# A change to a kernel

A Trainium2 kernel in raw Bass. Each change is traced through the code before it is run; then its result is given, and at the end why.

## The inputs

From the reference program:

~~~python
D_MODEL = 1024
BATCH = 1
SEQ = 256
DEPTH = 2
N_MIXERS = 2
SB_HEADS = 16
SB_HEAD_DIM = D_MODEL // SB_HEADS
SB_BLOCK = 128
RET_HEADS = 4
RET_QK_DIM = D_MODEL // RET_HEADS
RET_V_DIM = 2 * D_MODEL // RET_HEADS
RET_CHUNK = 128
ROPE_BASE = 10000.0
MLP_HIDDEN = 4 * D_MODEL
RMS_EPS = 1e-6
GN_EPS = 1e-6
N_SB_LAYERS = (DEPTH + N_MIXERS - 1) // N_MIXERS
N_RET_LAYERS = DEPTH // N_MIXERS
F32 = jnp.float32
N_A_LAYERS = DEPTH // 2
N_B_LAYERS = DEPTH - N_A_LAYERS
EPS = 1e-6
NEG_INF = -1e30
ROPE_THETA = 10000.0
GLA_HEADS = 4
GLA_DK = D_MODEL // (2 * GLA_HEADS)
GLA_DV = D_MODEL // GLA_HEADS
GLA_GATE_RANK = 16
GLA_TAU = 16.0
GLA_CHUNK = 64
GLA_IN = 2 * GLA_HEADS * GLA_DK + 2 * GLA_HEADS * GLA_DV + GLA_GATE_RANK
NSA_HEADS = 16
NSA_KV_HEADS = 4
NSA_GROUP = NSA_HEADS // NSA_KV_HEADS
NSA_HEAD_DIM = D_MODEL // NSA_HEADS
CMP_BLOCK = 32
CMP_STRIDE = 16
CMP_HIDDEN = 4 * NSA_HEAD_DIM
SEL_BLOCK = 64
SEL_TOPK = 16
WINDOW = 512
NSA_QCHUNK = 32
FFN_DIM = 2816
def setup_inputs(seed=0):
    out = dict(first_inputs(seed))
    for name, value in second_inputs(seed + 1).items():
        if name != "x":
            out[name + "_2"] = value
    return out
def setup_inputs(seed=0):
    import zlib
    import numpy as np
    out = dict(_drawn_inputs(seed))
    spreads = {}
    factors = {'norm_ffn_2': 3.129,
     'gla_norm_2': 4.837,
     'kv_norm_2': 8.0,
     'cmp_pe_k_2': 64.0,
     'cmp_pe_v_2': 64.0,
     'ffn_conv_b_2': 3.095,
     'norm_final_2': 8.678}
    for name, (base, spread) in spreads.items():
        noise = np.random.default_rng([zlib.crc32(name.encode()), seed]).standard_normal(out[name].shape)
        drawn = base * np.exp(spread * noise) if base else spread * noise
        out[name] = __import__('jax').numpy.asarray(drawn.astype(out[name].dtype))
    for name, factor in factors.items():
        out[name] = (out[name] * factor).astype(out[name].dtype)
    return out
~~~

## The kernel

This version passes the check below. Parts that the changes do not touch are left out, as marked.

~~~python
import numpy as np
import concourse.bass as bass
from concourse import mybir
F32 = mybir.dt.float32
F32R = mybir.dt.float32r
I32 = mybir.dt.int32
ALU = mybir.AluOpType
ACT = mybir.ActivationFunctionType
AX = mybir.AxisListType
T = 256
D = 1024
P = 128
TT = T // P
KT = D // P
PIECE = 2048
RING = 3
EPS = 1e-6
# ... lines 18 to 32 left out
S_ID = S_ALPHA + 512
# ... lines 34 to 45 left out
G_SB = 0
G_MLP = (16, 80)
G_RET = 48
G_GLA = 112
G_FFN = (128, 179)
G_NSA = 161
G_END = 212
ARENA = 17408
def build(nc, ws, small, narrow, tables, decay, rows, x_in, out):
    from contextlib import ExitStack
    ctx = ExitStack()
    with ctx:
        def sb(name, shape, dt=F32):
            return ctx.enter_context(nc.sbuf_tensor(name, shape, dt))
        def sem(name):
            return ctx.enter_context(nc.semaphore(name))
        ring = sb("ring", [P, RING, PIECE])
        w_hi, w_lo = sb("w_hi", [P, RING, PIECE], F32R), sb("w_lo", [P, RING, PIECE], F32R)
        h = sb("h", [P, TT, D])
        x_hi, x_lo = sb("x_hi", [P, KT, T], F32R), sb("x_lo", [P, KT, T], F32R)
        y_hi, y_lo = sb("y_hi", [P, 12, T], F32R), sb("y_lo", [P, 12, T], F32R)
# ... lines 67 to 71 left out
        power = sb("power", [P, 16])
        arena = sb("arena", [P, ARENA])
        ps = ctx.enter_context(nc.psum_tensor("ps", [P, 8, 512], F32))
        ident = sm[:, S_ID:S_ID + P]
        ssq, msq, rstd = stat[:, 0:2], stat[:, 2:4], stat[:, 4:6]
# ... lines 77 to 79 left out
        def region(at, *dims):
            n = int(np.prod(dims))
            assert at + n <= ARENA, (at, n)
            v = arena[:, at:at + n]
            if len(dims) == 2:
                v = v.rearrange("p (a b) -> p a b", b=dims[1])
            if len(dims) == 3:
                v = v.rearrange("p (a b c) -> p a b c", b=dims[1], c=dims[2])
            return v
# ... lines 89 to 101 left out
        gl_v, gl_r = region(2048, TT, D), region(4096, TT, D)
        gl_c, gl_x, gl_l = region(6144, 4, T), region(7168, 4, T), region(8192, 4, T)
        gl_w = [region(9216 + 1024 * j, 4, T) for j in range(8)]
        gl_a = [region(8192, 4, P), region(8192 + 512, 4, P)]
        gl_nat = region(9216, TT, 16)
        gl_across = gl_x[:, 0:2, :].rearrange("p a (b c) -> p (a b) c", c=P)
        gl_low = gl_l[0:16, 0, :]
# ... lines 109 to 115 stand in the diff
        ns_gate = region(7104, TT, 48)
        ns_m = region(7200, 2, 2, 2)
        ns_l = region(7208, 2, 2, 2)
        ns_f = region(7216, 2, 2, 2)
        ns_cm, ns_cl = region(7232, TT, 16), region(7264, TT, 16)
        ns_vbd = region(7296, 2, 8, 64)
        ns_kd = region(8320, 2, NSA_KV, T)
        ns_v = region(10368, TT, 512)
        ns_q, ns_qr = region(11392, KT, T), region(13440, KT, T)
        ns_k, ns_t1 = region(15488, 2, 2, T), region(16512, 2, T)
        ns_p = region(15488, 2, 2, 384)
        ns_cs, ns_cp = region(15488, TT, 16, CMP), region(16000, 4, P)
# ... lines 128 to 134 stand in the diff
        done = sem("piece_done")
        n_ready = sem("narrow_split")
        ss_ready, ms_ready, rstd_ready = sem("sumsq_ready"), sem("meansq_ready"), sem("rstd_ready")
        xs_ready, xt_done = sem("xs_ready"), sem("norm_transposed")
        xT_hi, xT_lo = sem("xT_hi"), sem("xT_lo")
        h_ready = sem("h_ready")
        pow_ready = sem("power_ready")
        act_step, dve_step = sem("act_step"), sem("dve_step")
        stored = sem("stored")
        class Evac:
            def __init__(self, name):
                self.freed = sem(name + "_unit_freed")
# ... lines 147 to 150 left out
        class Hidden:
# ... lines 152 to 155 left out
            def down(self, c):
                return self.g0 + 4 if c == 0 else self.g0 + 4 + self.dn + (c - 1) * (2 + self.dn) + \
                    (2 if c < self.chunks - 1 else 0)
# ... lines 159 to 171 left out
            def each(self):
# ... lines 173 to 175 left out
        H_AT = [0, 4, 8, 12, 16, 18, 22, 26, 30, 34]
# ... lines 177 to 180 left out
        sbz, sbc, sbe, sbl, sbm = sem("sb_z"), sem("sb_clipped"), sem("sb_exp"), sem("sb_log"), sem("sb_softplus")
        sbs, sbt, sbx, sba, sbo, sbv = (sem("sb_masked"), sem("sb_summed"), sem("sb_weights"), sem("sb_wmasked"),
                                        sem("sb_out"), sem("sb_out_copied"))
        mlp_s = [(sem(f"mlp{i}_freed"), sem(f"mlp{i}_hidden"), sem(f"mlp{i}_hi"), sem(f"mlp{i}_square")) for i in range(2)]
        y_h = sem("sb_out_hi")
        ffn_s = [(sem(f"ffn{i}_freed"), sem(f"ffn{i}_hidden"), sem(f"ffn{i}_base"), sem(f"ffn{i}_tap"),
                  sem(f"ffn{i}_silu"), sem(f"ffn{i}_product"), sem(f"ffn{i}_hi")) for i in range(2)]
        rt_qk, rt_sc, rt_dec, rt_o, rt_of, rt_ms, rt_rs, rt_yr, rt_tr, rt_ya, rt_yd = (
            sem("ret_qk"), sem("ret_scores"), sem("ret_decayed"), sem("ret_o"), sem("ret_o_free"),
            sem("ret_var"), sem("ret_rstd"), sem("ret_y"), sem("ret_transposed"), sem("ret_yT_hi"), sem("ret_yT_lo"))
        gl_pj, gl_x_r, gl_e, gl_lg, gl_df, gl_ex, gl_wr, gl_lv, gl_cp, gl_o, gl_s, gl_m, gl_p, gl_yr, gl_tr, gl_ya, gl_yd, gl_rg = (
            sem("gla_small_proj"), sem("gla_logit"), sem("gla_exp"), sem("gla_log"), sem("gla_diff"), sem("gla_decay"),
            sem("gla_w"), sem("gla_level"), sem("gla_level_copied"), sem("gla_o"), sem("gla_sumsq"), sem("gla_meansq"),
            sem("gla_rstd"), sem("gla_y"), sem("gla_transposed"), sem("gla_yT_hi"), sem("gla_yT_lo"), sem("gla_gate"))
        gl_sl, gl_nt, ns_xf, ns_xhr = sem("gla_silu"), sem("gla_natural"), sem("nsa_blocks_f32"), sem("nsa_blocks_hi")
        ns_pj, ns_xr, ns_hd, ns_sq, ns_u1, ns_th, ns_hr, ns_kv, ns_kcr, ns_vr, ns_qrr = (
            sem("nsa_small_proj"), sem("nsa_blocks"), sem("nsa_hidden"), sem("nsa_square"), sem("nsa_inner"),
            sem("nsa_tanh"), sem("nsa_gelu"), sem("nsa_cmp_kv"), sem("nsa_kc"), sem("nsa_vbd"), sem("nsa_roped"))
        ns_kdr, ns_cq, ns_ci, ns_ce, ns_cpr, ns_ct, ns_cc = (
            sem("nsa_kd"), sem("nsa_cmp_scores"), sem("nsa_cmp_shifted"), sem("nsa_cmp_exp"), sem("nsa_cmp_p"),
            sem("nsa_cmp_pT"), sem("nsa_cmp_pT_copied"))
        ns_qk, ns_add, ns_mx, ns_ex, ns_co, ns_pr, ns_tp, ns_tc, ns_o, ns_oc, ns_ot, ns_oa, ns_od = (
            sem("nsa_scores"), sem("nsa_masked"), sem("nsa_max"), sem("nsa_exp"), sem("nsa_coef"), sem("nsa_p"),
            sem("nsa_pT"), sem("nsa_pT_copied"), sem("nsa_o"), sem("nsa_o_copied"), sem("nsa_oT"),
            sem("nsa_oT_hi"), sem("nsa_oT_lo"))
# ... lines 206 to 212 stand in the diff
                src = ws[g] if turn is None else ws[bass.ds(turn * RING + g, 1), :, :].rearrange("a p n -> p (a n)")
                sp.dma_start(ring[:, g % RING, :], src).then_inc(weights_in[g % RING], 16)
            for g in range(RING):
                stream(g)
            turns = (G_END - RING) // RING
            with sp.Fori(0, turns) as turn:
                for g in range(RING, 2 * RING):
# ... lines 220 to 222 left out
            for t in range(TT):
                sp.wait_ge(xs_ready, 2 * len(XS_OF) + t + 1)
                sp.dma_start(out[t * P:(t + 1) * P, :], xs[:, t, :]).then_inc(stored, 16)
            sp.wait_ge(stored, 16 * TT)
        @block.gpsimd
        def _(pool):
            gp = nc.gpsimd
# ... lines 230 to 237 stand in the diff
                    r = gp.affine_select(out=d, in_=d, compare_op=ALU.is_gt, fill=0.0, base=0,
                                         pattern=[[0, 2], [1, P]], channel_multiplier=-1)
                return r
# ... lines 241 to 252 left out
            for u in range(8):
# ... lines 254 to 258 left out
                gp.tensor_tensor(v[:, 1, :], b[:, 0:T], a[:, T:2 * T], ALU.add).then_inc(rt_qk, 1)
            pool.wait_ge(rt_ms, 1)
            gp.tensor_tensor(rs8, ms8, power[:, 0:8], ALU.pow).then_inc(rt_rs, 1)
# ... lines 262 to 265 left out
            for t in range(TT):
                pool.wait_ge(gl_sl, t + 1)
                gp.tensor_tensor(gl_r[:, t, :], gl_r[:, t, :], rowg[:, :], ALU.mult).then_inc(gl_rg, 1)
            pool.wait_ge(gl_m, 1)
            gp.tensor_tensor(rs8, ms8, power[:, 0:8], ALU.pow).then_inc(gl_p, 1)
            norm_power(6)
            def ffn(n):
                freed, ready, base, tap, sl, pr, hh = ffn_s[n]
                st = ffn_h[n]
                def up(c, turn):
                    for u in (2 * c, 2 * c + 1):
# ... lines 277 to 281 left out
                        gp.tensor_tensor(y_lo[:, i, :], prod[:, u % 2, :], y_hi[:, i, :].bitcast(F32), ALU.subtract)\
                          .then_inc(ready, 1)
                st.run(pool, up, lambda c, turn: None)
            ffn(0)
            norm_power(7)
# ... lines 287 to 293 stand in the diff
            norm_power(8)
            ffn(1)
            norm_power(9)
        @block.tensor
        def _(pe):
            mm = nc.tensor.matmul
            def norm(n):
                for t in range(TT):
                    if n in XS_OF:
                        pe.wait_ge(xs_ready, 2 * XS_OF[n] + t + 1)
                    for k in range(KT):
                        r = nc.tensor.transpose(ps[:, 4 + k // 2, (k % 2) * T + t * P:(k % 2) * T + (t + 1) * P],
                                                xs[:, t, k * P:(k + 1) * P], ident)
                        if t == 1 and k % 2 == 1:
                            r.then_inc(xt_done, 1)
# ... lines 309 to 311 left out
            def split(g, turn=None, each=0):
                pe.wait_ge(lo_ready, plus(g + 1, turn, each))
            def mm3(o, lh, ll, rh, rl, start, stop):
                mm(o, lh, rh, start=start, stop=False, skip_group_check=True)
                mm(o, lh, rl, start=False, stop=False, skip_group_check=True)
                return mm(o, ll, rh, start=False, stop=stop, skip_group_check=True)
            def transposed(g, u, freed, first=None, turn=None, each=0, units=0):
# ... lines 319 to 329 left out
                r.then_inc(done, 1)
            def natural(g, u, freed):
                for e in range(2):
                    split(g + e)
                    s = (g + e) % RING
                    for t in range(TT):
                        if e == 0 and u + t >= 3:
                            pe.wait_ge(freed, u + t - 2)
                        for k in range(4):
                            x = 4 * e + k
                            r = mm3(ps[:, bank(u + t), :], x_hi[:, x, t * P:(t + 1) * P], x_lo[:, x, t * P:(t + 1) * P],
                                    w_hi[:, s, k * 512:(k + 1) * 512], w_lo[:, s, k * 512:(k + 1) * 512],
                                    x == 0, x == KT - 1)
                    r.then_inc(done, 1)
# ... lines 344 to 354 stand in the diff
                    for i in range(2):
                        transposed(st.up(c) + i, 2 * c + i, freed, first=n if c + i == 0 else None,
                                   turn=turn, each=st.each, units=6)
                def down(c, turn):
                    pe.wait_ge(ready, plus(2 * c + 2, turn, 6))
                    for i in range(st.dn):
                        accumulate(st.down(c) + i, (4 * (c % 3) + 2 * i, 4 * (c % 3) + 2 * i + 1), c == 0 and i == 0,
                                   c == st.chunks - 1 and i == st.dn - 1, turn, st.each)
                st.run(pe, up, down)
            def transpose_pair(b, src, g):
                for k in range(2):
                    for t in range(TT):
# ... lines 367 to 373 stand in the diff
            for c in range(2):
                natural(G_SB + 8 + 2 * c, 8 + 2 * c, sb_u.freed)
            ntri, none = tab[:, C_NTRI:C_NTRI + P], tab[:, C_NONE:C_NONE + P]
# ... lines 377 to 460 left out
            pe.wait_ge(n_ready, 2)
# ... lines 462 to 526 left out
            for i in range(2):
                pe.wait_ge(ns_xr, i + 1)
                for e in range(2):
# ... lines 530 to 537 left out
                    r.then_inc(done, 1)
# ... lines 539 to 583 left out
            def ns_qk_(it):
                br, pr = it // 8, it % 8
                if it == 0:
                    pe.wait_ge(ns_kdr, 2)
                    pe.wait_ge(ns_qrr, 4)
                else:
                    pe.wait_ge(ns_add, it)
                for i in range(2):
                    o = 64 * i
                    kd = ns_kd[o:o + 64, br, pr // 2, :]
                    q = ns_qr[o:o + 64, pr, :]
                    mm(ps[:, 4 + i, 0:P], q[:, 0:P], kd[:, 0:P], start=True, stop=True)
                    r = mm(ps[:, 4 + i, P:384], q[:, P:T], kd, start=True, stop=True)
                r.then_inc(ns_qk, 1)
            def ns_t_(it):
                pe.wait_ge(ns_pr, it + 1)
# ... lines 600 to 606 stand in the diff
                pe.wait_ge(ns_tc, it + 1)
                for i in range(2):
                    hd = 2 * pr + i
                    v = ns_v[:, :, br * 256 + (hd // 4) * 64:br * 256 + (hd // 4) * 64 + 64]
                    c = (hd % 8) * 64
                    p_ = ns_p[:, it % 2, i, :]
                    mm(ps[:, hd // 8, c:c + 64], p_[:, 0:P], v[:, 0, :], start=False, stop=br == 1,
                       skip_group_check=True)
                    mm(ps[:, 2 + hd // 8, c:c + 64], p_[:, P:T], v[:, 0, :], start=False, stop=False,
                       skip_group_check=True)
                    r = mm(ps[:, 2 + hd // 8, c:c + 64], p_[:, T:384], v[:, 1, :], start=False, stop=br == 1,
# ... lines 618 to 626 stand in the diff
            ns_pv_(15).then_inc(ns_o, 1)
            pe.wait_ge(ns_oc, 4)
            for g in range(4):
                transpose_pair(4 + g, ns_on, g).then_inc(ns_ot, 1)
            for i in range(4):
                pe.wait_ge(ns_od, i + 1)
                accumulate(G_NSA + 14 + i, (2 * i, 2 * i + 1), i == 0, i == 3)
            norm(8)
            hidden(8, ffn_h[1], ffn_s[1][0], ffn_s[1][1])
        @block.scalar
        def _(act):
            A = nc.scalar.activation
            steps = [0]
            act.dma_start(sm[:, :], small).then_inc(loaded, 16)
# ... lines 641 to 654 stand in the diff
                s = g % RING
                act.wait_ge(weights_in[s], 16 * (g // RING + 1) + (0 if turn is None else turn * (16 * each // RING)))
                A(w_hi[:, s, :], ring[:, s, :], ACT.Copy).then_inc(hi_ready, 1)
            def refill(g, turn=None, each=0):
                if g + RING < G_END:
                    act.wait_ge(done, plus(g + 1, turn, each))
                    hi(g + RING, turn, each)
            def norm_tiles(n):
                i = XT_OF[n]
                for b in range(4):
                    act.wait_ge(xt_done, 4 * i + b + 1)
                    for k in (2 * b, 2 * b + 1):
# ... lines 667 to 674 stand in the diff
                    act.wait_ge(freed, after)
                act.wait_ge(done, g + 1)
                A(dst, ps[:, bank(u), :], func, scale=scale).then_inc(freed, 1)
            def mlp(n):
                freed, ready, hh, sq = mlp_s[n]
                st = mlp_h[n]
                def up(c, turn):
                    for u in (2 * c, 2 * c + 1):
                        g = st.up(c) + u % 2
                        act.wait_ge(done, plus(g + 1, turn, st.each))
                        if u >= 2:
                            act.wait_ge(ready, plus(u - 1, turn, 6))
                        A(relu[:, u % 2, :], ps[:, bank(u), :], ACT.Relu).then_inc(freed, 1)
                        act.wait_ge(freed, plus(u + 1, turn, 6))
                        i = 4 * (c % 3) + 2 * (u % 2)
                        A(y_hi[:, i:i + 2, :], relu[:, u % 2, :].rearrange("p (a t) -> p a t", t=T), ACT.Square)\
# ... lines 691 to 697 stand in the diff
                freed, ready, base, tap, sl, pr, hh = ffn_s[n]
                st = ffn_h[n]
# ... lines 700 to 703 left out
                def up(c, turn):
                    for u in (2 * c, 2 * c + 1):
                        g = st.up(c) + u % 2
                        act.wait_ge(done, plus(g + 1, turn, st.each))
                        if u >= 2:
                            act.wait_ge(ready, plus(u - 1, turn, 6))
                        for e in range(2):
                            r = A(conv[:, u % 2, e, :], ps[:, bank(u), e * T:(e + 1) * T], ACT.Identity,
                                  scale=par(u, 4 + e, turn), bias=par(u, 6 + e, turn))
                        r.then_inc(base, 1)
                        refill(g, turn, st.each)
                        act.wait_ge(freed, plus(u + 1, turn, 6))
                        A(silu[:, u % 2, :], conv[:, u % 2, 0, :], ACT.Silu).then_inc(sl, 1)
# ... lines 717 to 730 stand in the diff
            for c in range(2):
                refill(G_SB + 8 + 2 * c)
                for t in range(TT):
                    evac(8 + 2 * c + t, G_SB + 9 + 2 * c, sb_v[:, t, c * 512:(c + 1) * 512], sb_u.freed)
                refill(G_SB + 9 + 2 * c)
            def sb_soft(p):
                e = sb_e[:, p % 2, :, :]
                act.wait_ge(sbc, p + 1)
                A(e, e, ACT.Exp).then_inc(sbe, 1)
                act.wait_ge(sbe, p + 1)
                A(e, e, ACT.Ln, bias=1.0).then_inc(sbl, 1)
            def sb_hi(p):
                act.wait_ge(sbo, p + 1)
                A(y_hi[:, p, :], ps[:, p % 2, 0:T], ACT.Copy).then_inc(y_h, 1)
            sb_soft(0)
            sb_soft(1)
            for p in range(8):
                act.wait_ge(sbt, p + 1)
                b = 4 + 2 * (p % 2)
                A(sb_a[:, p % 2, :, :], ps[:, b:b + 2, 0:384], ACT.Exp).then_inc(sbx, 1)
                if p:
                    sb_hi(p - 1)
# ... lines 753 to 766 stand in the diff
                refill(G_RET + 8 + 2 * c)
                for t in range(TT):
                    evac(8 + 2 * c + t, G_RET + 9 + 2 * c, (rt_v if c < 4 else rt_g)[:, t, (c % 4) * 512:(c % 4 + 1) * 512],
                         rt_u.freed, func=ACT.Copy if c < 4 else ACT.Silu, after=8 if c + t == 0 else None)
                refill(G_RET + 9 + 2 * c)
            act.wait_ge(rt_rs, 1)
            for i in range(8):
                v = rt_g[:, i % 2, (i // 2) * 512:(i // 2 + 1) * 512]
                act.wait_ge(rt_of, i + 1)
                A(v, v, ACT.Copy, scale=rs8[:, i:i + 1]).then_inc(rt_yr, 1)
            for g in range(10):
                if g < 8:
                    act.wait_ge(rt_tr, g + 1)
                    if g >= 6:
                        act.wait_ge(done, G_RET + 24 + g - 6 + 1)
# ... lines 782 to 794 stand in the diff
            for u in range(1, 5):
                dst = (gl_q if u < 3 else gl_k)[:, 2 * ((u - 1) % 2):2 * ((u - 1) % 2) + 2, :]
                evac(u, G_GLA + u - 1, dst, gl_u.freed, scale=P ** -0.5 if u < 3 else 1.0, after=1 if u == 1 else None)
                refill(G_GLA + u - 1)
            act.wait_ge(gl_x_r, 1)
            A(gl_l[:, :, :], gl_l[:, :, :], ACT.Exp).then_inc(gl_e, 1)
            act.wait_ge(gl_e, 1)
            A(gl_l[:, :, :], gl_l[:, :, :], ACT.Ln, bias=1.0).then_inc(gl_lg, 1)
            for j in range(8):
# ... lines 804 to 806 left out
                A(w, w, ACT.Exp, scale=-1.0 / 16.0).then_inc(gl_ex, 1)
# ... lines 808 to 813 left out
            for t in range(TT):
                act.wait_ge(gl_u.freed, 15)
                A(gl_r[:, t, :], gl_r[:, t, :], ACT.Silu).then_inc(gl_sl, 1)
            for t in range(TT):
                act.wait_ge(gl_o, t + 1)
                junk = (gl_c, gl_w[0])[t]
                for hd in range(GLA_HEADS):
                    r = A(junk[:, hd, :], ps[:, 4 + 2 * t + hd // 2, (hd % 2) * T:(hd % 2 + 1) * T], ACT.Square,
                          accum_out=ss8[:, 4 * t + hd:4 * t + hd + 1])
                r.then_inc(gl_s, 1)
# ... lines 824 to 837 stand in the diff
                    src = ps[64 * o:64 * o + 64, bank(u), :].rearrange("p (a t) -> p a t", t=T)
                    A(ns_raw[0:64, u, o:o + 3:2, :], src, ACT.Copy)
                    r = A(ns_raw[64:128, u, o:o + 3:2, 0:T - 1], src[:, :, 1:T], ACT.Copy)
                r.then_inc(ns_u.freed, 1)
                refill(G_NSA + u)
            for u in range(2, 4):
                evac(u, G_NSA + u, ns_k[:, u - 2, :, :], ns_u.freed)
# ... lines 845 to 848 left out
            for i in range(2):
                act.wait_ge(ns_xf, i + 1)
                A(ns_xh[:, i, :, :], ns_x[:, i, :, :], ACT.Copy).then_inc(ns_xhr, 1)
            refill(G_NSA + 5)
            norm_tiles("7b")
            for i in range(2):
                refill(G_NSA + 6 + 2 * i)
                act.wait_ge(done, G_NSA + 8 + 2 * i)
                x = ps[:, i, 0:128].rearrange("p (c n) -> p c n", n=64)[:, :, 0:60]
                A(ns_h[:, i, :, 0:60], x, ACT.Square).then_inc(ns_sq, 1)
                act.wait_ge(ns_u1, i + 1)
                A(ns_h[:, i, :, 0:60], ns_h[:, i, :, 0:60], ACT.Tanh, scale=0.7978845608028654).then_inc(ns_th, 1)
# ... lines 861 to 869 left out
            A(ns_kc[:, :, :], ps[:, 2, 0:64], ACT.Copy, scale=0.5).then_inc(ns_kcr, 1)
            act.wait_ge(ns_ci, 1)
            A(ns_cs[:, :, :, :], ns_cs[:, :, :, :], ACT.Exp).then_inc(ns_ce, 1)
            act.wait_ge(ns_ct, 1)
            A(ns_cp[:, :, :], ps[:, 7, :], ACT.Copy).then_inc(ns_cc, 1)
            def ns_exp(it):
# ... lines 876 to 912 stand in the diff
                V.tensor_tensor(w_lo[:, s, :], ring[:, s, :], w_hi[:, s, :].bitcast(F32), ALU.subtract).then_inc(lo_ready, 1)
            def refill(g, turn=None, each=0):
                if g + RING < G_END:
                    lo(g + RING, turn, each)
            def norm_tiles(n):
                i = XT_OF[n]
                for b in range(4):
                    dve.wait_ge(xT_hi, 4 * i + b + 1)
                    for k in (2 * b, 2 * b + 1):
                        c = S_GAIN + GAIN_OF[n] * KT + k
# ... lines 923 to 945 stand in the diff
                freed, ready, hh, sq = mlp_s[n]
                st = mlp_h[n]
                def up(c, turn):
                    for u in (2 * c, 2 * c + 1):
                        dve.wait_ge(freed, plus(u + 1, turn, 6))
                        v = relu[:, u % 2, :]
                        V.tensor_tensor(square[:, u % 2, :], v, v, ALU.mult).then_inc(sq, 1)
                        dve.wait_ge(sq, plus(u + 1, turn, 6))
                        dve.wait_ge(hh, plus(u + 1, turn, 6))
                        i = 4 * (c % 3) + 2 * (u % 2)
                        V.tensor_tensor(y_lo[:, i:i + 2, :], square[:, u % 2, :].rearrange("p (a t) -> p a t", t=T),
# ... lines 957 to 964 stand in the diff
                st = ffn_h[n]
                col = S_CONV + n * FFN_TILES * 8
# ... lines 967 to 969 left out
                def up(c, turn):
                    for u in (2 * c, 2 * c + 1):
                        dve.wait_ge(base, plus(u + 1, turn, 6))
                        for e in range(2):
                            v = conv[:, u % 2, e, 1:T]
                            V.scalar_tensor_tensor(v, ps[:, bank(u), e * T:(e + 1) * T - 1], par(u, 2 + e, turn), v,
                                                   ALU.mult, ALU.add).then_inc(tap, 1)
                        dve.wait_ge(tap, plus(2 * u + 2, turn, 12))
                        for e in range(2):
                            v = conv[:, u % 2, e, 2:T]
                            r = V.scalar_tensor_tensor(v, ps[:, bank(u), e * T:(e + 1) * T - 2], par(u, e, turn), v,
                                                       ALU.mult, ALU.add)
# ... lines 982 to 995 stand in the diff
            def clip(p):
                dve.wait_ge(sbz, p + 1)
# ... lines 998 to 1001 left out
            def out_copy(p):
                dve.wait_ge(y_h, p + 1)
                V.tensor_tensor(y_lo[:, p, :], ps[:, p % 2, 0:T], y_hi[:, p, :].bitcast(F32), ALU.subtract).then_inc(sbv, 1)
# ... lines 1005 to 1009 left out
            for p in range(8):
                if p + 1 < 8:
                    softplus(p + 1)
                if p:
                    out_copy(p - 1)
# ... lines 1015 to 1027 stand in the diff
            for u in range(8):
                dve.wait_ge(done, G_RET + u + 1)
                if u >= 2:
                    dve.wait_ge(rt_qk, u - 1)
                src = ps[:, bank(u), :].rearrange("p (a t) -> p a t", t=T)
                V.tensor_tensor(rt_c[:, u % 2, :].rearrange("p (a t) -> p a t", t=T), src, cos, ALU.mult)
# ... lines 1034 to 1038 left out
            for hd in range(RET_HEADS):
                dve.wait_ge(rt_sc, hd + 1)
                c = 384 * hd
                V.tensor_tensor(rt_s[:, hd, :], ps[:, 4 + hd, 0:384], rt_decay[:, c:c + 384], ALU.mult).then_inc(rt_dec, 1)
            for i in range(8):
# ... lines 1044 to 1047 left out
                V.scalar_tensor_tensor(v, ps[:, i % 4, :], mv[:, i, 0:1], v, ALU.subtract, ALU.mult).then_inc(rt_of, 1)
            V.tensor_scalar(ms8, mv[:, :, 1], EPS, None, ALU.add).then_inc(rt_ms, 1)
            for g in range(10):
# ... lines 1051 to 1064 stand in the diff
            dve.sem_inc(gl_nt, 1)
            dve.wait_ge(gl_pj, 2)
            V.tensor_copy(gl_low, ps[0:16, 7, 0:T]).then_inc(gl_nt, 1)
            for g in range(4):
                refill(G_GLA + g)
# ... lines 1070 to 1100 left out
            for j in range(8):
# ... lines 1102 to 1105 left out
                V.tensor_tensor(w[:, :, n // 2:n], w[:, :, n // 2:n], level(gl_q, j)[:, :, n // 2:n],
                                ALU.mult).then_inc(gl_wr, 1)
# ... lines 1108 to 1121 left out
            V.tensor_scalar(ms8, ss8, 1.0 / 256, EPS, ALU.mult, ALU.add).then_inc(gl_m, 1)
            dve.wait_ge(gl_p, 1)
            for t in range(TT):
                dve.wait_ge(gl_rg, t + 1)
                for hd in range(GLA_HEADS):
                    v = gl_r[:, t, hd * 256:(hd + 1) * 256]
                    r = V.scalar_tensor_tensor(v, ps[:, 4 + 2 * t + hd // 2, (hd % 2) * T:(hd % 2 + 1) * T],
                                               rs8[:, 4 * t + hd:4 * t + hd + 1], v, ALU.mult, ALU.mult)
                r.then_inc(gl_yr, 1)
# ... lines 1131 to 1143 stand in the diff
                refill(G_NSA + g)
            for i in range(2):
                dve.wait_ge(ns_u.freed, i + 1)
# ... lines 1147 to 1158 left out
            for i in range(2):
# ... lines 1160 to 1164 left out
                V.tensor_tensor(a, x, a, ALU.mult).then_inc(ns_u1, 1)
# ... lines 1166 to 1185 left out
            for i in range(6):
# ... lines 1187 to 1189 left out
                V.tensor_tensor(ns_t2[:, :, :], ps[:, bank(10 + i), :].rearrange("p (a t) -> p a t", t=T), rsin,
                                ALU.mult).then_inc(ns_u.freed, 1)
# ... lines 1192 to 1199 left out
                else:
                    V.tensor_tensor(ns_qr[:, 2 * (i - 2):2 * (i - 2) + 2, :], ns_t1[:, :, :], ns_t2[:, :, :],
                                    ALU.add).then_inc(ns_qrr, 1)
                    dve.wait_ge(ns_qrr, i - 1)
            dve.wait_ge(ns_kv, 2)
            for g in range(2):
                V.tensor_tensor(ns_vbd[:, g, :, :], ps[:, 3, g * 64:(g + 1) * 64].unsqueeze(1).broadcast_to([P, 8, 64]),
                                tab[:, C_BD:C_BD + 8].unsqueeze(2).broadcast_to([P, 8, 64]), ALU.mult).then_inc(ns_vr, 1)
# ... lines 1208 to 1224 left out
            link(V.tensor_tensor(ns_cl[:, :, :], ns_cl[:, :, :], ns_gate[:, :, 0:16], ALU.mult))
            for t in range(TT):
                r = V.tensor_tensor(ns_cs[:, t, :, :], ns_cs[:, t, :, :], cmask(C_CMUL, t).broadcast_to([P, 16, CMP]),
                                    ALU.mult)
            link(r)
# ... lines 1230 to 1238 stand in the diff
                dve.wait_ge(ns_add, it + 1)
                for t in range(2):
# ... lines 1241 to 1268 stand in the diff
    c = np.zeros((4, P, TAB), f)
    decay = np.zeros((P, DECAY), f)
    i = np.arange(P)
# ... lines 1272 to 1390 left out
~~~

## The check

Each version is built for the chip and then run in the instruction-level simulator with its race detector on. The run must end, and the outputs must be finite and agree with the reference within bounds. A version can fail by a data race, a semaphore race, a deadlock, NaN or inf, wrong values, a read of memory that it has not written, or a refusal by the build. The simulator fills memory that was never written with NaN and refuses most reads of bytes that still belong to an earlier tile.

## Change 1, to the kernel above

~~~diff
--- before.py
+++ after.py
@@ -109,7 +109,7 @@
         ns_raw = region(2048, 2, NSA_KV, T)
         ns_x = region(4096, 2, 16, 60)
         ns_t2 = region(4096, 2, T)
-        ns_s = region(4096, 2, 2, 384)
+        ns_s = region(4096, 3 * 2, 384).rearrange("p (s i) n -> p s i n", i=2)
         ns_h = region(6016, 4, 2, 64)
         ns_hv = region(6528, 2, 2, P)
         ns_kc = region(7040, NSA_KV, CMP)
@@ -128,7 +128,8 @@
         ns_on = region(2048, TT, D)
         ns_xh = y_hi[:, 0:8, :].rearrange("p a t -> p (a t)")[:, 0:1920].rearrange("p (i l n) -> p i l n", i=2, n=60)
         ns_xl = y_lo[:, 0:8, :].rearrange("p a t -> p (a t)")[:, 0:1920].rearrange("p (i l n) -> p i l n", i=2, n=60)
-        loaded = sem("small_loaded")
+        loaded, x_loaded = sem("small_loaded"), sem("x_loaded")
+        half_done = sem("first_token_tile_done")
         tab_in, row_in = sem("tables_loaded"), sem("row_loaded")
         weights_in = [sem(f"weights_in{s}") for s in range(RING)]
         hi_ready, lo_ready = sem("piece_hi"), sem("piece_lo")
@@ -206,7 +207,8 @@
         block = ctx.enter_context(nc.Block())
         @block.sync
         def _(sp):
-            sp.dma_start(h[:, :, :], x_in.rearrange("(t p) d -> p t d", p=P)).then_inc(loaded, 16)
+            for t in range(TT):
+                sp.dma_start(h[:, t, :], x_in[t * P:(t + 1) * P, :]).then_inc(x_loaded, 16)
             def stream(g, turn=None):
                 if turn is not None or g >= RING:
                     sp.wait_ge(lo_ready, plus(g - RING + 1, turn, RING))
@@ -230,8 +232,9 @@
             gp.memset(power[:, :], -0.5).then_inc(pow_ready, 1)
             pool.wait_ge(pow_ready, 1)
             def norm_power(n):
-                pool.wait_ge(ms_ready, n + 1)
-                gp.tensor_tensor(rstd, msq, power[:, 0:2], ALU.pow).then_inc(rstd_ready, 1)
+                for t in range(TT):
+                    pool.wait_ge(ms_ready, 2 * n + t + 1)
+                    gp.tensor_tensor(rstd[:, t:t + 1], msq[:, t:t + 1], power[:, 0:1], ALU.pow).then_inc(rstd_ready, 1)
             norm_power(0)
             def below(v):
                 for d in (v[:, :, 0:P], v[:, :, T:384]):
@@ -287,7 +290,7 @@
             for it in range(16):
                 pool.wait_ge(ns_co, it + 1)
                 for t in range(2):
-                    v = ns_s[:, it % 2, :, P * t:P * t + P * (t + 1)]
+                    v = ns_s[:, it % 3, :, P * t:P * t + P * (t + 1)]
                     f = ns_f[:, it % 2, :, t:t + 1].broadcast_to([P, 2, P * (t + 1)])
                     r = gp.tensor_tensor(v, v, f, ALU.mult)
                 r.then_inc(ns_pr, 1)
@@ -344,11 +347,13 @@
             def accumulate(g, tiles, first, last, turn=None, each=0):
                 split(g, turn, each)
                 s = g % RING
-                for k, tile in enumerate(tiles):
-                    for j in range(4):
-                        t, c = j // 2, k * D + (j % 2) * 512
-                        r = mm3(ps[:, j, :], y_hi[:, tile, t * P:(t + 1) * P], y_lo[:, tile, t * P:(t + 1) * P],
-                                w_hi[:, s, c:c + 512], w_lo[:, s, c:c + 512], first and k == 0, last and k == 1)
+                order = [(k, j) for k in range(2) for j in range(4)]
+                for k, j in sorted(order, key=lambda kj: kj[1]) if last else order:
+                    t, c = j // 2, k * D + (j % 2) * 512
+                    r = mm3(ps[:, j, :], y_hi[:, tiles[k], t * P:(t + 1) * P], y_lo[:, tiles[k], t * P:(t + 1) * P],
+                            w_hi[:, s, c:c + 512], w_lo[:, s, c:c + 512], first and k == 0, last and k == 1)
+                    if last and (k, j) == (1, 1):
+                        r.then_inc(half_done, 1)
                 r.then_inc(done, 1)
             def hidden(n, st, freed, ready):
                 def up(c, turn):
@@ -367,7 +372,7 @@
                         r = nc.tensor.transpose(ps[:, b, k * T + t * P:k * T + (t + 1) * P],
                                                 src[:, t, (2 * g + k) * P:(2 * g + k + 1) * P], ident)
                 return r
-            pe.wait_ge(loaded, 48)
+            pe.wait_ge(loaded, 32)
             norm(0)
             for u in range(8):
                 transposed(G_SB + u, u, sb_u.freed, first=0 if u == 0 else None)
@@ -600,7 +605,7 @@
                 for i in range(2):
                     for j in range(3):
                         r = nc.tensor.transpose(ps[:, 6 + i, j * P:(j + 1) * P],
-                                                ns_s[:, it % 2, i, j * P:(j + 1) * P], ident)
+                                                ns_s[:, it % 3, i, j * P:(j + 1) * P], ident)
                 r.then_inc(ns_tp, 1)
             def ns_pv_(it):
                 br, pr = it // 8, it % 8
@@ -618,9 +623,10 @@
                            skip_group_check=True)
                 return r
             ns_qk_(0)
+            ns_qk_(1)
             for it in range(16):
-                if it + 1 < 16:
-                    ns_qk_(it + 1)
+                if it + 2 < 16:
+                    ns_qk_(it + 2)
                 if it:
                     ns_pv_(it - 1)
                 ns_t_(it)
@@ -641,14 +647,15 @@
             act.dma_start(narrow_raw, narrow).then_inc(loaded, 16)
             act.dma_start(tab[:, :], tables[0]).then_inc(tab_in, 16)
             act.dma_start(rowg[:, :], rows[0:1, :].partition_broadcast(P)).then_inc(row_in, 16)
-            act.wait_ge(loaded, 48)
             def link(ins):
                 steps[0] += 1
                 ins.then_inc(act_step, 1)
                 act.wait_ge(act_step, steps[0])
             def sumsq(n):
                 for t in range(TT):
-                    if H_AT[n]:
+                    if n == 0:
+                        act.wait_ge(x_loaded, 16 * (t + 1))
+                    else:
                         act.wait_ge(h_ready, H_AT[n] - (2 if n != 5 else 1) * (1 - t))
                     A(xs[:, t, :], h[:, t, :], ACT.Square, accum_out=ssq[:, t:t + 1]).then_inc(ss_ready, 1)
             def hi(g, turn=None, each=0):
@@ -667,8 +674,9 @@
                         c = S_GAIN + GAIN_OF[n] * KT + k
                         r = A(x_hi[:, k, :], ps[:, 4 + b, (k % 2) * T:(k % 2 + 1) * T], ACT.Copy, scale=sm[:, c:c + 1])
                     r.then_inc(xT_hi, 1)
-            def norm(n):
+            def norm(n, g):
                 sumsq(n)
+                refill(g)
                 norm_tiles(n)
             def evac(u, g, dst, freed, func=ACT.Copy, scale=1.0, after=None):
                 if after is not None:
@@ -691,7 +699,7 @@
                             .then_inc(hh, 1)
                         refill(g, turn, st.each)
                 def down(c, turn):
-                    for i in range(st.dn):
+                    for i in range(st.dn - (c == st.chunks - 1)):
                         refill(st.down(c) + i, turn, st.each)
                 st.run(act, up, down)
             def ffn(n):
@@ -717,14 +725,19 @@
                         act.wait_ge(pr, plus(u + 1, turn, 6))
                         A(y_hi[:, 4 * (c % 3) + u % 2, :], prod[:, u % 2, :], ACT.Copy).then_inc(hh, 1)
                 def down(c, turn):
-                    for i in range(st.dn):
+                    for i in range(st.dn - (c == st.chunks - 1)):
                         refill(st.down(c) + i, turn, st.each)
                 st.run(act, up, down)
-            for g in range(RING):
+            sumsq(0)
+            hi(0)
+            act.wait_ge(loaded, 32)
+            norm_tiles(0)
+            for g in range(1, RING):
                 hi(g)
             A(n_hi[:, :], narrow_raw, ACT.Copy).then_inc(n_ready, 1)
-            norm(0)
             for u in range(8):
+                if u == 4:
+                    act.wait_ge(n_ready, 2)
                 evac(u, G_SB + u, (sb_q if u < 4 else sb_k)[:, 2 * (u % 4):2 * (u % 4) + 2, :], sb_u.freed,
                      scale=0.125 if u < 4 else 1.0)
                 refill(G_SB + u)
@@ -753,14 +766,15 @@
                 if p + 2 < 8:
                     sb_soft(p + 2)
             sb_hi(7)
-            for i in range(4):
+            for i in range(3):
                 refill(G_SB + 12 + i)
             sumsq(1)
+            refill(G_SB + 15)
             act.dma_start(tab[:, :], tables[1]).then_inc(tab_in, 16)
             act.dma_start(rt_decay, decay).then_inc(tab_in, 16)
             norm_tiles(1)
             mlp(0)
-            norm(2)
+            norm(2, G_MLP[0] + 31)
             for u in range(8):
                 refill(G_RET + u)
             for c in range(8):
@@ -782,13 +796,15 @@
                     i = 2 * g % 12
                     A(y_hi[:, i:i + 2, :], ps[:, 4 + g % 4, :].rearrange("p (a t) -> p a t", t=T), ACT.Copy)\
                         .then_inc(rt_ya, 1)
-                if g >= 2:
+                if 2 <= g < 9:
                     refill(G_RET + 24 + g - 2)
             sumsq(3)
+            refill(G_RET + 31)
             act.dma_start(tab[:, :], tables[2]).then_inc(tab_in, 16)
             norm_tiles(3)
             mlp(1)
             sumsq(4)
+            refill(G_MLP[1] + 31)
             sumsq(5)
             act.dma_start(rowg[:, :], rows[1:2, :].partition_broadcast(P)).then_inc(row_in, 16)
             norm_tiles(5)
@@ -824,14 +840,15 @@
             for g in range(4):
                 act.wait_ge(gl_tr, g + 1)
                 A(y_hi[:, 2 * g:2 * g + 2, :], ps[:, g, :].rearrange("p (a t) -> p a t", t=T), ACT.Copy).then_inc(gl_ya, 1)
-            for i in range(4):
+            for i in range(3):
                 refill(G_GLA + 12 + i)
             sumsq(6)
+            refill(G_GLA + 15)
             act.dma_start(tab[:, :], tables[3]).then_inc(tab_in, 16)
             act.dma_start(rowg[:, :], rows[2:3, :].partition_broadcast(P)).then_inc(row_in, 16)
             norm_tiles(6)
             ffn(0)
-            norm(7)
+            norm(7, G_FFN[0] + 32)
             for u in range(2):
                 act.wait_ge(done, G_NSA + u + 1)
                 for o in range(2):
@@ -876,37 +893,39 @@
                 act.wait_ge(ns_mx, it + 1)
                 for i in range(2):
                     for t in range(2):
-                        v = ns_s[:, it % 2, i, P * t:P * t + P * (t + 1)]
+                        v = ns_s[:, it % 3, i, P * t:P * t + P * (t + 1)]
                         r = A(v, v, ACT.Exp, bias=ns_m[:, it % 2, i, t:t + 1], accum_out=ns_l[:, it % 2, i, t:t + 1])
                 r.then_inc(ns_ex, 1)
+            def ns_copy(it):
+                act.wait_ge(ns_tp, it + 1)
+                A(ns_p[:, it % 2, :, :], ps[:, 6:8, 0:384], ACT.Copy).then_inc(ns_tc, 1)
             ns_exp(0)
             for it in range(16):
+                if it:
+                    ns_copy(it - 1)
                 if it + 1 < 16:
                     ns_exp(it + 1)
-                act.wait_ge(ns_tp, it + 1)
-                A(ns_p[:, it % 2, :, :], ps[:, 6:8, 0:384], ACT.Copy).then_inc(ns_tc, 1)
+            ns_copy(15)
             for g in range(4):
                 act.wait_ge(ns_ot, g + 1)
                 A(y_hi[:, 2 * g:2 * g + 2, :], ps[:, 4 + g, :].rearrange("p (a t) -> p a t", t=T), ACT.Copy)\
                     .then_inc(ns_oa, 1)
-            for i in range(4):
+            for i in range(3):
                 refill(G_NSA + 14 + i)
-            norm(8)
+            norm(8, G_NSA + 17)
             ffn(1)
             sumsq(9)
         @block.vector
         def _(dve):
             V = nc.vector
-            steps = [0]
+            steps, residuals = [0], [0]
             def link(ins):
                 steps[0] += 1
                 ins.then_inc(dve_step, 1)
                 dve.wait_ge(dve_step, steps[0])
-            dve.wait_ge(loaded, 48)
-            def mean_square(n):
-                dve.wait_ge(ss_ready, 2 * n + 2)
-                V.tensor_scalar(msq, ssq, 1.0 / D, EPS, ALU.mult, ALU.add).then_inc(ms_ready, 1)
-                dve.wait_ge(rstd_ready, n + 1)
+            def mean_square(n, t):
+                dve.wait_ge(ss_ready, 2 * n + t + 1)
+                V.tensor_scalar(msq[:, t:t + 1], ssq[:, t:t + 1], 1.0 / D, EPS, ALU.mult, ALU.add).then_inc(ms_ready, 1)
             def lo(g, turn=None, each=0):
                 s = g % RING
                 dve.wait_ge(hi_ready, plus(g + 1, turn, each))
@@ -923,23 +942,36 @@
                         r = V.scalar_tensor_tensor(x_lo[:, k, :], ps[:, 4 + b, (k % 2) * T:(k % 2 + 1) * T],
                                                    sm[:, c:c + 1], x_hi[:, k, :].bitcast(F32), ALU.mult, ALU.subtract)
                     r.then_inc(xT_lo, 1)
-            def norm(n):
-                mean_square(n)
+            def scaled(n):
                 for t in range(TT):
+                    if t:
+                        mean_square(n, t)
+                    dve.wait_ge(rstd_ready, 2 * n + t + 1)
                     V.tensor_scalar(xs[:, t, :], h[:, t, :], rstd[:, t:t + 1], None, ALU.mult).then_inc(xs_ready, 1)
+            def norm(n, *late):
+                scaled(n)
                 norm_tiles(n)
+                for g in late:
+                    refill(g)
             def y_pair(i, b, ready):
                 V.tensor_tensor(y_lo[:, i:i + 2, :], ps[:, b, :].rearrange("p (a t) -> p a t", t=T),
                                 y_hi[:, i:i + 2, :].bitcast(F32), ALU.subtract).then_inc(ready, 1)
             def natural_norm(n, row, dst, ready):
                 dve.wait_ge(row_in, 16 * (row + 1))
-                mean_square(n)
                 for t in range(TT):
+                    if t:
+                        mean_square(n, t)
+                    dve.wait_ge(rstd_ready, 2 * n + t + 1)
                     V.scalar_tensor_tensor(dst[:, t, :], h[:, t, :], rstd[:, t:t + 1], rowg[:, :],
                                            ALU.mult, ALU.mult).then_inc(ready, 1)
-            def residual(g):
-                dve.wait_ge(done, g + 1)
+            def residual(n, g):
                 for j in range(4):
+                    if j == 0:
+                        residuals[0] += 1
+                        dve.wait_ge(half_done, residuals[0])
+                    if j == 2:
+                        mean_square(n, 0)
+                        dve.wait_ge(done, g + 1)
                     v = h[:, j // 2, (j % 2) * 512:(j % 2 + 1) * 512]
                     V.tensor_tensor(v, ps[:, j, :], v, ALU.add).then_inc(h_ready, 1)
             def mlp(n):
@@ -957,8 +989,9 @@
                                         y_hi[:, i:i + 2, :].bitcast(F32), ALU.subtract).then_inc(ready, 1)
                         refill(st.up(c) + u % 2, turn, st.each)
                 def down(c, turn):
-                    for i in range(st.dn):
-                        refill(st.down(c) + i, turn, st.each)
+                    if c < st.chunks - 1:
+                        for i in range(st.dn):
+                            refill(st.down(c) + i, turn, st.each)
                 st.run(dve, up, down)
             def ffn(n):
                 freed, ready, base, tap, sl, pr, hh = ffn_s[n]
@@ -982,14 +1015,19 @@
                         r.then_inc(freed, 1)
                         refill(st.up(c) + u % 2, turn, st.each)
                 def down(c, turn):
-                    for i in range(st.dn):
-                        refill(st.down(c) + i, turn, st.each)
+                    if c < st.chunks - 1:
+                        for i in range(st.dn):
+                            refill(st.down(c) + i, turn, st.each)
                 st.run(dve, up, down)
-            for g in range(RING):
+            mean_square(0, 0)
+            scaled(0)
+            lo(0)
+            dve.wait_ge(loaded, 32)
+            norm_tiles(0)
+            for g in range(1, RING):
                 lo(g)
             dve.wait_ge(n_ready, 1)
             V.tensor_tensor(n_lo[:, :], narrow_raw, n_hi[:, :].bitcast(F32), ALU.subtract).then_inc(n_ready, 1)
-            norm(0)
             def banks(p):
                 b = 4 + 2 * (p % 2)
                 return ps[:, b:b + 2, 0:384]
@@ -1015,13 +1053,13 @@
                 if p + 2 < 8:
                     clip(p + 2)
             out_copy(7)
-            for i in range(4):
+            for i in range(2):
                 refill(G_SB + 12 + i)
-            residual(G_SB + 15)
-            norm(1)
+            residual(1, G_SB + 15)
+            norm(1, G_SB + 14, G_SB + 15)
             mlp(0)
-            residual(G_MLP[0] + 31)
-            norm(2)
+            residual(2, G_MLP[0] + 31)
+            norm(2, G_MLP[0] + 30, G_MLP[0] + 31)
             dve.wait_ge(tab_in, 48)
             cos = tab[:, C_COS:C_COS + T].unsqueeze(1).broadcast_to([P, 2, T])
             sin = tab[:, C_SIN:C_SIN + T].unsqueeze(1).broadcast_to([P, 2, T])
@@ -1051,14 +1089,15 @@
                 if g < 8:
                     dve.wait_ge(rt_ya, g + 1)
                     y_pair(2 * g % 12, 4 + g % 4, rt_yd)
-                if g >= 2:
+                if 2 <= g < 8:
                     refill(G_RET + 24 + g - 2)
-            residual(G_RET + 31)
-            norm(3)
+            residual(3, G_RET + 31)
+            norm(3, G_RET + 30, G_RET + 31)
             mlp(1)
-            residual(G_MLP[1] + 31)
+            residual(4, G_MLP[1] + 31)
             natural_norm(4, 0, h, h_ready)
-            norm(5)
+            mean_square(5, 0)
+            norm(5, G_MLP[1] + 30, G_MLP[1] + 31)
             dve.wait_ge(gl_pj, 1)
             V.tensor_copy(gl_nat[:, :, :], ps[:, 4, 0:32].rearrange("p (t n) -> p t n", n=16)).then_inc(gl_u.freed, 1)
             dve.wait_ge(gl_u.freed, 1)
@@ -1131,13 +1170,13 @@
             for g in range(4):
                 dve.wait_ge(gl_ya, g + 1)
                 y_pair(2 * g, g, gl_yd)
-            for i in range(4):
+            for i in range(2):
                 refill(G_GLA + 12 + i)
-            residual(G_GLA + 15)
-            norm(6)
+            residual(6, G_GLA + 15)
+            norm(6, G_GLA + 14, G_GLA + 15)
             ffn(0)
-            residual(G_FFN[0] + 32)
-            norm(7)
+            residual(7, G_FFN[0] + 32)
+            norm(7, G_FFN[0] + 32)
             link(V.memset(ns_h[:, 2:4, :, :], 0.0))
             dve.wait_ge(tab_in, 80)
             for g in range(4):
@@ -1230,9 +1269,9 @@
             V.tensor_tensor(c3, c3, cl.unsqueeze(2).broadcast_to([P, 32, CMP]), ALU.mult).then_inc(ns_cpr, 1)
             def ns_scores(it):
                 dve.wait_ge(ns_qk, it + 1)
-                if it >= 2:
-                    dve.wait_ge(ns_tp, it - 1)
-                s = ns_s[:, it % 2, :, :]
+                if it >= 3:
+                    dve.wait_ge(ns_tp, it - 2)
+                s = ns_s[:, it % 3, :, :]
                 V.tensor_tensor(s, ps[:, 4:6, 0:384],
                                 tab[:, C_CAUSAL:C_CAUSAL + 384].unsqueeze(1).broadcast_to([P, 2, 384]), ALU.add)\
                  .then_inc(ns_add, 1)
@@ -1241,28 +1280,33 @@
                     r = V.tensor_reduce(ns_m[:, it % 2, :, t], s[:, :, P * t:P * t + P * (t + 1)], AX.X, ALU.max,
                                         negate=True)
                 r.then_inc(ns_mx, 1)
-            ns_scores(0)
-            for it in range(16):
-                if it + 1 < 16:
-                    ns_scores(it + 1)
+            def ns_coef(it):
                 dve.wait_ge(ns_ex, it + 1)
                 l, f = ns_l[:, it % 2, :, :], ns_f[:, it % 2, :, :]
                 link(V.reciprocal(f, l))
                 br, pr = it // 8, it % 8
                 g = ns_gate[:, :, 16 * (br + 1) + 2 * pr:16 * (br + 1) + 2 * pr + 2].rearrange("p t h -> p h t")
                 V.tensor_tensor(f, f, g, ALU.mult).then_inc(ns_co, 1)
+            ns_scores(0)
+            ns_coef(0)
+            ns_scores(1)
+            for it in range(16):
+                if it + 2 < 16:
+                    ns_scores(it + 2)
+                if it + 1 < 16:
+                    ns_coef(it + 1)
             dve.wait_ge(ns_o, 1)
             for j in range(4):
                 V.tensor_copy(ns_on[:, j // 2, (j % 2) * 512:(j % 2 + 1) * 512], ps[:, j, :]).then_inc(ns_oc, 1)
             for g in range(4):
                 dve.wait_ge(ns_oa, g + 1)
                 y_pair(2 * g, 4 + g, ns_od)
-            for i in range(4):
+            for i in range(2):
                 refill(G_NSA + 14 + i)
-            residual(G_NSA + 17)
-            norm(8)
+            residual(8, G_NSA + 17)
+            norm(8, G_NSA + 16, G_NSA + 17)
             ffn(1)
-            residual(G_FFN[1] + 32)
+            residual(9, G_FFN[1] + 32)
             natural_norm(9, 2, xs, xs_ready)
 def constants():
     f = np.float32
~~~

### Trace

1. The diff, in order.
   - `ns_s` grows from 2 to 3 slots at arena column 4096.
   - `x_loaded` and `half_done` are new. The input load becomes two DMAs, one per token tile, each `.then_inc(x_loaded, 16)`.
   - `norm_power` works per tile, and the pool indexes `ns_s` by `it % 3`.
   - `accumulate` reorders its last piece by bank and increments `half_done`.
   - `loaded` waits drop from 48 to 32.
   - PE runs `ns_qk_` two ahead.
   - ACT: `sumsq(0)` waits on `x_loaded`; refills move past `sumsq`; startup is reordered; `ns_copy` moves.
   - DVE: per-tile `mean_square`, a split `residual`, late refills, `ns_coef` separated.

2. `ns_s` space. Six rows of 384 make 2304 columns, 4096 to 6400. Slot 2 is 5632 to 6400 and overlaps the tail of `ns_x` (to 6016) and `ns_h` (6016 to 6528). Can it hit a live `ns_h`? `ns_h` holds the compression hidden values. DVE passes `dve.wait_ge(ns_kv, 2)`, the products made from them, long before `ns_scores(2)`. `ns_hv` starts at 6528, past the end. On the printed lines it closes.

3. The attention pipeline, first trips. DVE: scores 0, coef 0, scores 1, scores 2, coef 1, scores 3, coef 2. PE: qk 0, qk 1 (`ns_add` 1), qk 2 (`ns_add` 2), t 0 (`ns_pr` 1), qk 3, pv 0, t 1. ACT: exp 0, exp 1, copy 0, exp 2. Coef 0 needs exp 0, which needs `ns_mx` 1. Scores 3 needs `ns_tp` 1, hence t 0, pool 0 and coef 0. No cycle appears.

4. Its slots. `ns_s`: scores 3 rewrites slot 0 after `ns_tp` 1. `ns_m[0]`: scores 2 follows coef 0, which waited for `ns_ex` 1. `ns_l[0]`: exp 2 waits for `ns_mx` 3, issued after coef 0. `ns_f`: coef 2 follows scores 3, so pool 0 has finished. The tail is different: coef 15 runs at it = 14 with no scores 16 before it. Is pool 13's read of `ns_f[1]` finished? Coef 15 waits for `ns_ex` 16; exp 15 follows copy 13 on ACT, which waits for `ns_tp` 14, hence `ns_pr` 14. It is ordered. Banks 6 and 7: t 1 follows pv 0, which waited for `ns_tc` 1.

5. `accumulate`. For the last piece the order is (0,0),(1,0),(0,1),(1,1),(0,2) and so on, so `half_done` rises when banks 0 and 1 have their final product. The Trainium skill's PSUM page says matmuls complete in program order and that an increment on the matmul is a completion signal. DVE then reads banks 0 and 1 while PE writes 2 and 3: different banks, no collision. Eight `residual` calls count 1 to 8; eight phases end in a last piece.

6. Does `mean_square(n, 0)` inside `residual` deadlock? It waits for `ss_ready` 2n+1; ACT's `sumsq(n)` at t = 0 needs `h_ready` at `H_AT[n] - 2`, met by j = 0 and 1. ACT reaches it after one refill fewer. For SB, ACT's refill(G+14) runs hi(G+17), whose stream needs lo(G+14), done by DVE's earlier refill(G+11). Refill(G+15) needs lo(G+15), done by DVE's refill(G+12). MLP: `down(7)` is pieces 30 and 31; ACT keeps 30 and moves 31, DVE moves both. FFN: `down(10)` is 5+27 = 32, moved by both. RET: DVE does 24 to 29 in its loop, ACT 24 to 30. Every piece is refilled once.

7. Per-tile norms. `ms_ready` and `rstd_ready` count 2n+t+1 on both sides. Norm 4 writes `h` per tile after `rstd_ready` 9 and 10, so ACT has read that tile. `sumsq(5)` waits 17 and 18, matching `natural_norm`'s increments. `ssq[:, 0]` is rewritten only after `h_ready` 17, issued behind `mean_square(4, 0)`. The order holds.

8. Startup `loaded`. The remaining DMAs on it are two, `small` and `narrow`, so 32 is the full total. `sm` is read in `norm_tiles(0)` after that wait on ACT and DVE; PE waits before using `ident`. `n_hi` comes later than the ACT wait, and evac 4 waits for `n_ready` 2.

9. Startup `x_loaded`. SP issues `sp.dma_start(h[:, t, :], ...)` for t = 0 and then t = 1 with no wait between, both adding 16 to one semaphore. ACT waits `act.wait_ge(x_loaded, 16 * (t + 1))`, so 16 at t = 0. Does 16 mean that tile 0 landed? A 128-partition transfer uses 16 engines, each posting +1 when its own share lands. The Trainium skill's DMA page says completion is not FIFO per issuing engine, and warns that two DMAs in flight sharing one semaphore let a wait for the first be met by the second's early increments while the first is incomplete. For example, 15 from DMA 0 plus 1 from DMA 1 gives 16. The t = 1 wait at 32 is a full total and sound; the t = 0 wait is not.

10. Does another line close it? Before `A(xs[:, 0, :], h[:, 0, :], ACT.Square, ...)` ACT waits on nothing else for `h`; the former 48 total covered the whole load and is gone. `weights_in` is one semaphore per slot, and the printed `loaded` and `stored` waits name full totals; this wait names one of two DMAs in flight together. DVE's read of `h` in `scaled(0)` hangs on the same wait through `ss_ready` and `rstd_ready`. It stays open.

11. Weighing. The attention rotation, the bank split and the late refills all close. The fault met first is the wait at 16 on `x_loaded`, which increments of two unordered DMAs can meet; the detector should report a semaphore race at the start of the kernel. The main doubt is whether it treats two DMAs of one queue as ordered, in which case the rest looks sound and the run would pass. The forecast is a semaphore race.

Verdict before the run: it fails with a semaphore race (chance of passing: 17 in 100).

### Result

The version failed with a semaphore race.

~~~text
SemaphoreRace: Activation (I-7681) waits for semaphore $101 x_loaded >= 16, which can be met by SP (I-52) (incremented it to 16) and also by SP (I-53) (incremented it to 32): on hardware the wait may pass after either.
~~~

## Trying a fix

Step 9 found this. SP (I-52) and SP (I-53) are the loads of `h[:, 0, :]` and `h[:, 1, :]`; each adds 16 to `x_loaded`, so the Activation wait (I-7681) for at least 16 can be met by increments of both. Each tile needs its own semaphore, waited on at its full 16.

~~~diff
--- before.py
+++ after.py
@@ -129,5 +129,5 @@
         ns_xh = y_hi[:, 0:8, :].rearrange("p a t -> p (a t)")[:, 0:1920].rearrange("p (i l n) -> p i l n", i=2, n=60)
         ns_xl = y_lo[:, 0:8, :].rearrange("p a t -> p (a t)")[:, 0:1920].rearrange("p (i l n) -> p i l n", i=2, n=60)
-        loaded, x_loaded = sem("small_loaded"), sem("x_loaded")
+        loaded, x_loaded = sem("small_loaded"), [sem(f"x_loaded{t}") for t in range(TT)]
         half_done = sem("first_token_tile_done")
         tab_in, row_in = sem("tables_loaded"), sem("row_loaded")
@@ -209,5 +209,5 @@
         def _(sp):
             for t in range(TT):
-                sp.dma_start(h[:, t, :], x_in[t * P:(t + 1) * P, :]).then_inc(x_loaded, 16)
+                sp.dma_start(h[:, t, :], x_in[t * P:(t + 1) * P, :]).then_inc(x_loaded[t], 16)
             def stream(g, turn=None):
                 if turn is not None or g >= RING:
@@ -655,5 +655,5 @@
                 for t in range(TT):
                     if n == 0:
-                        act.wait_ge(x_loaded, 16 * (t + 1))
+                        act.wait_ge(x_loaded[t], 16)
                     else:
                         act.wait_ge(h_ready, H_AT[n] - (2 if n != 5 else 1) * (1 - t))
~~~

Each of the two semaphores now has one DMA and one wait at its full total, so no increment of the other tile can meet the wait. DVE reads `h` behind `ss_ready` and is covered too. One semaphore more is allocated, and left-out lines hide the exact total. The main risk is a second fault further on in the split norms or the attention rotation, which the early stop hid; the printed order of both closes. Chance of passing: 84 in 100.

The patched version passed the check.

The run confirms that one semaphore per tile removes the race, and in the simulator it bears out the rest of the change; the patched version was not run on a chip. The patch cures the fault and gives up nothing of the change. "Each tile needs its own semaphore" is too strict: a wait by SP at 16 before it issues the second load would also do, at the price of the loads' overlap.

## Why change 1 failed

The deciding rule comes from the message and from the Trainium skill's DMA page: two DMAs in flight on one semaphore can let a wait for the first pass early, and only the total of both is safe. Before the change `h` came in one DMA on `loaded`, and every reader waited for 48, the full total of three DMAs, so their order did not matter. A run on a chip could read stale data; this kernel was not run on one.

The trace in hindsight. Step 9 decided it, with the right pair and threshold, and step 10 holds. The 15 plus 1 example agrees with the skill page; the message names the two DMAs by their whole increments, and both give the same fault. The result settles the doubt in step 11: the semaphore increments of two DMAs issued from one queue, with no wait between them, are not taken as ordered. The pass of the patched version bears out, in the simulator, the closings of steps 2 to 8. Step 2 leaned on left-out lines for the last readers of `ns_x` and `ns_h`; step 6 leaned partly on unprinted loop bodies and on `Hidden.run`.

To carry over. When one load is split into several DMAs so that a consumer can start after the first, check that the first wait cannot be met by another DMA's increments on the same semaphore; while those DMAs are in flight together, only their full total is safe on a shared one.
